# A change to a kernel

A Trainium2 kernel in Tile. Each change is traced through the code before it is run; then its result is given, and at the end why.

## The inputs

From the reference program:

~~~python
D_MODEL = 1024
BATCH = 1
SEQ = 128
DEPTH = 1
DEC_BATCH = 1
DEC_SEQ = 1024
PAST_LEN = 128
GRID_W = 64
D_INNER = 2 * D_MODEL
D_SSD = D_INNER // 2
D_CM = D_INNER - D_SSD
SSD_HEAD_DIM = 64
N_SSD_HEADS = D_SSD // SSD_HEAD_DIM
N_SSD_GROUPS = 4
D_STATE = 128
D_CONV = 5
SSD_CHUNK = 128
CM_CHUNK = 128
N_CM_HEADS = 8
CM_HEAD_DIM = D_CM // N_CM_HEADS
D_FF = 4 * D_MODEL
N_MOD = 6
EPS = 1e-6
D_XBC = D_SSD + 2 * N_SSD_GROUPS * D_STATE
D_IN_PROJ = D_SSD + D_XBC + 2 * N_SSD_HEADS + 2 * D_CM
SPLITS = (D_SSD, D_SSD + D_XBC, D_SSD + D_XBC + 2 * N_SSD_HEADS, D_SSD + D_XBC + 2 * N_SSD_HEADS + D_CM)
kernel_name = "hybrid_ssd_chunkmlp_diffusion_step"
_first_inputs = setup_inputs
_narrow_inputs = setup_inputs
~~~

The reference program's inputs, by name, type and shape:

~~~text
x_prompt: float32 [1, 128, 1024]
x_sample: float32 [1, 1024, 1024]
state_ssd: float32 [1, 1, 2, 16, 64, 128]
c: float32 [1, 1024]
c_ctx: float32 [1024]
w_ada: float32 [1, 1024, 6144]
b_ada: float32 [1, 6144]
norm1_g: float32 [1, 1024]
w_in: float32 [1, 1024, 5152]
conv_w: float32 [1, 5, 2048]
conv_b: float32 [1, 2048]
dt_bias: float32 [1, 2, 16]
A_log: float32 [1, 2, 16]
d_skip: float32 [1, 16]
ssd_norm_g: float32 [1, 1024]
cm_ln_g: float32 [1, 1024]
cm_ln_b: float32 [1, 1024]
cm_w_s: float32 [1, 8, 128, 128]
cm_b_s: float32 [1, 8, 128]
w_out: float32 [1, 2048, 1024]
norm2_g: float32 [1, 1024]
w_ff1: float32 [1, 1024, 4096]
w_ff2: float32 [1, 4096, 1024]
final_norm_g: float32 [1024]
~~~

## The kernel

This version passes the check below. Parts that the changes do not touch are left out, as marked.

~~~python
from contextlib import ExitStack
import concourse.bass as bass
import concourse.tile as tile
from concourse import mybir
from concourse.masks import make_identity
from concourse._compat import with_exitstack
F32 = mybir.dt.float32
F32R = mybir.dt.float32r
AF = mybir.ActivationFunctionType
ALU = mybir.AluOpType
AX = mybir.AxisListType
P = 128
D = 1024
KD = 8
TP = 128
TS = 1024
T = TP + TS
NT = T // P
SL = 384
NS = T // SL
NH = 16
EPS = 1e-6
DFF = 4096
NV = 352
FB = 2
NEG = -1.0e9
_COLS = [("b_ada", 48), ("norm1_g", 8), ("norm2_g", 8), ("ssd_norm_g", 8), ("final_norm_g", 8), ("conv_b", 16),
         ("cm_ln_g", 8), ("cm_ln_b", 8), ("c", 8), ("c_ctx", 8), ("d_skip", 8), ("conv_w", 80)]
NCOL = sum(n for _, n in _COLS)
N_PM = 4
LAG_CONV = 4
Y_WEIGH = 3
Y_ST1 = 1
Y_ST2 = 2
Y_FWD = 1
Y_CHUNK = 2
Y_ADA = 3
AT_ADA = 27
AT_ROW = 8
FIRST = 7
LAG_MIX = 8
LAG_DECAY = 8
AT_N = (9, 14)
M_W2 = 4
AT_C = (1, 4)
AHEAD = 1
LO_DVE = "z"
MATS_AT = (0, 4, 8)
U_AT = (0, 2, 5, 7, 8)
TB = 288
NQ = T // (2 * TB)
NB = DFF // P // 4 - 1
SLOT = ((0, 3), (1, 2))
BANK = {1: 0, 2: 0, 7: 1, 4: 1, 5: 2, 3: 2, 6: 3}
W_OF = {1: 6, 2: 0, 4: 1, 5: 2, 6: 3, 7: 4, 3: 5}
H_OF = {1: 0, 2: 1, 3: 2, 5: 3, 6: 4, 7: 5, 4: 6}
RAW = ((0,1), (1,0), (0, 1))
W0 = (((0, 2),), ((2, 3), (3, 4)), ((4, 6),), ((6, 8),))
KG = ((0, 3), (3, 6), (6, 8))
def cut(c0, c1):
    if c0 < TP < c1:
        return [(c0, TP, 0), (TP, c1, 1)]
    return [(c0, c1, int(c0 >= TP))]
def parts(s):
    return cut(s * SL, (s + 1) * SL)
def scols(s):
    return slice(s * SL, (s + 1) * SL)
def cc(c):
    return slice(c * P + 4, c * P + 4 + P) if c else slice(0, P)
@with_exitstack
def hybrid_layer(ctx, tc, i, y_out, st_out):
    nc = tc.nc
    PS = bass.MemoryType.PSUM
    PE = mybir.EngineType.PE
    cst = ctx.enter_context(tc.tile_pool(name="cst", bufs=1))
    dr = ctx.enter_context(tc.tile_pool(name="dr", bufs=1, space=bass.MemoryType.DRAM))
    held = ExitStack()
    wp = held.enter_context(tc.tile_pool(name="wp", bufs=2, reuse_waits="tile"))
    hp = held.enter_context(tc.tile_pool(name="hp", bufs=6, reuse_waits="tile"))
    pm = held.enter_context(tc.tile_pool(name="pm", bufs=N_PM, space=PS, reuse_waits="tile"))
    pq = held.enter_context(tc.tile_pool(name="pq", bufs=1, space=PS, reuse_waits="tile"))
    stack = ExitStack()
    pools = {}
    def phase(side="left", **sizes):
        nonlocal stack
        stack.close()
        stack = ExitStack()
        for nm in list(pools):
            if nm not in ("x1", "sq"):
                del pools[nm]
        for nm, n in sizes.items():
            pools[nm] = stack.enter_context(tc.tile_pool(name=nm, bufs=n, side=side, reuse_waits="tile"))
    def tl(tag, name, shape, dtype=F32):
        return pools[tag].tile([P] + list(shape), dtype, tag=tag, name=name)
    def big(name, shape, dtype=F32):
        return tl("b", name, shape, dtype)
    def med(name, shape=(SL,)):
        return tl("m", name, shape)
    def hpair(name):
        return tuple(hp.tile([P, KD, SL], F32R, tag="h", name=f"{name}{x}") for x in "hl")
    def mps(name="acc", w=SL):
        return pm.tile([P, 512], F32, tag="acc", name=name)[:, :w]
    def bank(tag, name, shape):
        return pq.tile([P] + list(shape), F32, tag=tag, name=name, bufs={"tp": 2, "S": 1, "y": 5 - N_PM}[tag])
    xT_d = dr.tile([NS, P, KD, SL], F32, name="xT_d")
    mix_d = dr.tile([P, KD, T], F32, name="mix_d")
    xc_d = [dr.tile([P, T], F32, name=f"xc_d{k}") for k in range(KD)]
    y_d = [dr.tile([P, 2, T], F32, name=f"y_d{g}") for g in range(4)]
    yz_d = [dr.tile([P, T], F32, name=f"yz_d{k}") for k in range(KD)]
    ycm_d = [dr.tile([P, T], F32, name=f"ycm_d{k}") for k in range(KD)]
    sq_d = dr.tile([P, T], F32, name="sq_d")
    arow_d = dr.tile([NT, 32, P], F32, name="arow_d")
    x1_d = dr.tile([P, KD, T], F32, name="x1_d")
    hid_d = [dr.tile([NQ, 7, P, 2, 2, TB], F32, name=f"hid_d{n}") for n in range(NB)]
    end_d = [dr.tile([2, P, T], F32, name=f"end_d{n}") for n in range(4)]
    vec = cst.tile([P, NCOL], F32, name="vec")
    nc.sync.dma_start(vec, i["vec"])
    eps_t = cst.tile([P, 1], F32, name="eps_t")
    nc.vector.memset(eps_t, EPS)
    ones = cst.tile([P, P], F32, name="ones")
    nc.vector.memset(ones, 1.0)
    ident = cst.tile([P, P], F32, name="ident")
    make_identity(nc, ident)
    off = {}
    r0 = 0
    for nm, n in _COLS:
        off[nm] = (r0, n)
        r0 += n
    def vcols(nm):
        return vec[:, off[nm][0]:off[nm][0] + off[nm][1]]
    def vcol(nm, k):
        return vec[:, off[nm][0] + k:off[nm][0] + k + 1]
    modT = cst.tile([P, 48, 2], F32, name="modT")
    gain1 = cst.tile([P, KD, 2], F32, name="gain1")
    gain2 = cst.tile([P, KD, 2], F32, name="gain2")
    g_half = cst.tile([P, KD], F32, name="g_half")
    dtr, lcol, wst, atot = (cst.tile([P, NT, 32], F32, name=nm) for nm in ("dtr", "lcol", "wst", "atot"))
    def split(hi, lo, src, lo_eng):
        nc.scalar.copy(hi, src)
        lo_eng.tensor_tensor(out=lo, in0=src, in1=hi.bitcast(F32), op=ALU.subtract)
    def wtile(src, name, tag="w", lo_eng=None):
        if tag == "w":
            raw = wp.tile([P, KD, P], F32, tag="raw", name=name + "r", bufs=2)
            hi, lo = (wp.tile([P, KD, P], F32R, tag="w", name=name + x, bufs=4) for x in "hl")
        else:
            raw = tl(tag + "r", name + "r", (KD, P))
            hi, lo = (tl(tag, name + x, (KD, P), F32R) for x in "hl")
        nc.sync.dma_start(raw, src)
        split(hi, lo, raw, lo_eng or nc.gpsimd)
        return hi, lo
    def product(ps, w, act, beside=None):
        wh, wl = w
        ah, al = act
        n = 0
        for k in range(KD):
            for a, b in ((wh, ah), (wh, al), (wl, ah)):
                nc.tensor.matmul(ps, a[:, k, :], b[:, k, :], start=n == 0, stop=n == 3 * KD - 1)
                n += 1
                if beside and n % KD == 0:
                    beside()
    def rms_factor(reds, name):
        w = reds[0].shape[-1]
        ps = mps(name + "p", w)
        for n, r in enumerate(reds):
            nc.tensor.matmul(ps, ones, r, start=n == 0, stop=n == len(reds) - 1)
        rs = med(name + "s", (w,))
        nc.scalar.activation(rs, ps, AF.Sqrt, bias=eps_t, scale=1.0 / D)
        nc.vector.reciprocal(rs, rs)
        return rs
    def modulate(xk, s, gain, sh0, hs, rs, ks=range(KD)):
        c0 = s * SL
        for a, b, v in parts(s):
            r = slice(a - c0, b - c0)
            for k in ks:
                o = med("hn")[:, :b - a]
                nc.vector.scalar_tensor_tensor(out=o, in0=xk[k][:, r], scalar=gain[:, k, v:v + 1], in1=rs[:, r],
                                               op0=ALU.mult, op1=ALU.mult)
                nc.scalar.activation(hs[0][:, k, r], o, AF.Identity, bias=modT[:, sh0 + k, v:v + 1])
                nc.vector.scalar_tensor_tensor(out=hs[1][:, k, r], in0=o, scalar=modT[:, sh0 + k, v:v + 1],
                                               in1=hs[0][:, k, r].bitcast(F32), op0=ALU.add, op1=ALU.subtract)
    phase(b=14, vg=4, m=4, xm=2, wa=2, ws=2, tab=1, cond=1, am=1)
    tab = tl("tab", "tab", (320,))
    nc.sync.dma_start(tab, i["sincos"])
    cw = cst.tile([P, 80], F32, name="cw")
    nc.vector.tensor_scalar(out=cw, in0=vcols("conv_w"), scalar1=0.5, scalar2=None, op0=ALU.mult)
    cbh = cst.tile([P, 16], F32, name="cbh")
# ... lines 187 to 190 left out
    for v, nm in ((0, "c_ctx"), (1, "c")):
        th = cst.tile([P, KD], F32, name=f"th{v}")
        nc.scalar.activation(th, vcols(nm), AF.Tanh, scale=0.5)
# ... lines 194 to 197 left out
        ps = bank("y", "adaps", (256,))
# ... lines 199 to 222 left out
    def ada(r):
        ps = bank("S", "adaps", (512,))
        for k in range(KD):
            for j2 in range(2):
                wa = tl("wa", "wa", (D,)) if j2 else wp.tile([P, D], F32, tag="raw", name="wa", bufs=2)
# ... lines 228 to 234 left out
        am = wp.tile([P, 512], F32, tag="raw", name="am", bufs=2)
# ... lines 236 to 241 left out
        for v in range(2):
            nc.vector.tensor_tensor(
                out=modT[:, 16 * r:16 * r + 16, v].rearrange("p (j q) -> p j q", q=4),
                in0=tq.rearrange("p q (j e) -> p j q e", e=32)[:, :, :, v],
                in1=vcols("b_ada")[:, 16 * r:16 * r + 16].rearrange("p (j q) -> p j q", q=4), op=ALU.add)
    def mkgain(g, sc0, nm):
        for v in range(2):
            nc.vector.scalar_tensor_tensor(out=g[:, :, v], in0=modT[:, sc0:sc0 + 8, v], scalar=1.0,
                                           in1=vcols(nm), op0=ALU.add, op1=ALU.mult)
    def place(x, k, s, eng):
        for a, b, v in parts(s):
            if v == 0:
                continue
            o = x[:, a - s * SL:b - s * SL].rearrange("p (r c) -> p r c", c=64)
            r0, r1 = (a - TP) // 64, (b - TP) // 64
            if k < 4:
                pos = tab[:, k * 16 + r0:k * 16 + r1].unsqueeze(2).to_broadcast([P, r1 - r0, 64])
            else:
                pos = tab[:, 64 * (k - 3):64 * (k - 2)].unsqueeze(1).to_broadcast([P, r1 - r0, 64])
            eng.tensor_tensor(out=o, in0=o, in1=pos, op=ALU.add)
    def square(x, acc):
        sq = med("sq")
        nc.scalar.activation(sq, x, AF.Square)
        if acc is not None:
            nc.vector.tensor_tensor(out=sq, in0=sq, in1=acc, op=ALU.add)
        return sq
    def first_norm(s):
        acc = None
        if s < 2:
            x = hp.tile([P, KD, SL], F32, tag="h", name=f"x{s}")
# ... lines 272 to 290 left out
    xk, acc = first_norm(0)
    rs = rms_factor([acc], "n")
    wv = []
    def wv_tiles(n):
        for a, b in KG:
            if n == 0 and a < 6:
                wv.append([wp.tile([P, 3, NV], F32R, tag="w", name="wv" + x, bufs=4) for x in "hl"])
            else:
                wv.append([big("wv" + x, (3, NV), F32R) for x in "hl"])
    def load_wv(n, pieces, eng=nc.gpsimd):
        for a, b in pieces:
            wh, wl = wv[3 * n + a // 3]
            r = slice(a % 3, a % 3 + b - a)
            raw = tl("wa", "vraw", (3, NV)) if RAW[n][a % len(RAW[n])] else wp.tile([P, 3, NV], F32, tag="raw", name="vraw", bufs=2)
            raw = raw[:, :b - a, :]
            d = nc.sync.dma_start(raw, i["w_v"][n, :, a:b, :])
            split(wh[:, r, :], wl[:, r, :], raw, eng)
        return d.ins
    region = ExitStack()
    region.enter_context(tc.manual_schedule(engines={PE}))
# ... lines 311 to 313 left out
    def spawn(gen, delay, kind=0):
        work.append([clock[0] + delay, gen, kind])
# ... lines 316 to 328 left out
    def wait_for(key):
        while key not in done:
            yield -1
    def v_products(n, k, js, pss, s):
        for j, ps in zip(js, pss):
            tt = slice(j * P, (j + 1) * P)
            a, b = h[s][0][:, k, tt], h[s][1][:, k, tt]
            wh, wl = (x[:, k % 3, :] for x in wv[3 * n + k // 3])
            for e, (x, w) in enumerate(((a, wh), (a, wl), (b, wh))):
                nc.tensor.matmul(ps[:, :NV], x, w, start=k == e == 0, stop=k == KD - 1 and e == 2)
            clock[1] += 3
            if clock[1] >= KD:
                clock[1] -= KD
                tick()
    early_ps = [[mps("vps") for _ in range(3)], [bank("S", "vps", (NV,)), bank("tp", "vps", (NV,)), mps("vps")]]
    row = cst.tile([P, 64 + NH], F32, name="row")
    todo = [(n, k) for q in range(0, KD, 2) for n in range(2) for k in (q, q + 1)]
    t = 0
    for q in range(4):
        for _ in first_ada(q):
# ... lines 349 to 362 left out
        x1 = first_norm(1)
# ... lines 364 to 370 left out
    def row_sums():
        for q in range(2):
            ps = bank("tp", "rps", (4, P))
            nc.tensor.matmul(ps, ones, wsT[:, 4 * q:4 * q + 4, :], start=True, stop=True)
            for j in range(4):
                k = 4 * q + j
                nc.vector.scalar_tensor_tensor(out=bsb[:, k, :], in0=ps[:, j, :], scalar=vcol("cm_ln_b", k),
                                               in1=bsb[:, k, :], op0=ALU.mult, op1=ALU.add)
            yield 3
    def x_stores():
        for s, x in ((0, xk), (1, x1[0])):
            for k in range(KD):
                nc.sync.dma_start(xT_d[s, :, k, :], x[k])
    def next_norm(s, xk, acc):
        rs = rms_factor([acc], "n")
        modulate(xk, s, gain1, 0, h[s], rs)
        yield 1
    def later_ada():
        yield from ada(1)
        yield from ada(2)
        mkgain(gain2, 32, "norm2_g")
    def mix(s, vgs):
        mv = wp.tile([P, 3, 2], F32, tag="mv", name="mv")
        for j in range(3):
            st6 = wp.tile([P, 2, 6], F32, tag="st6", name="st6")
# ... lines 396 to 398 left out
        rstd = wp.tile([P, 3], F32, tag="rstd", name="rstd")
# ... lines 400 to 420 left out
        A, t0, t1, t2 = (x.rearrange("p c h -> p (c h)") for x in (dtr, wst, atot, lcol))
# ... lines 422 to 445 left out
        def dirs(t, d):
            return t.rearrange("p c (g d e) -> p (c g) d e", d=2, e=4)[:, :, d, :]
# ... lines 448 to 452 left out
        ps = bank("y", "tps", (NT, 32))
        nc.tensor.matmul(ps, ones, atot, start=True, stop=True)
# ... lines 455 to 461 left out
        for c0 in range(0, NT, 3):
# ... lines 463 to 503 left out
    first = []
# ... lines 505 to 509 left out
    phase(xtm=1, mask=1, st=6, M=3, xw=1, xs=6, hf=2, yo=2, cb=1, H=2, B=2, cv=4, xp=2, m=2)
# ... lines 511 to 518 left out
    def conv(kind, g, m, xp):
        acc = tl("cv", "cv", (1156,))
# ... lines 521 to 528 left out
        G = groups[g]
# ... lines 530 to 535 left out
        else:
# ... lines 537 to 539 left out
            if m % 2:
                spawn(scan(g, G), LAG_CONV + 1, 1)
    def totm(src, put, gap):
        for c0 in range(0, NT, 4):
            n = min(4, NT - c0)
            ps = bank("tp", "tmp", (4, P))
            for c in range(n):
                nc.tensor.transpose(ps[:, c, :], src[:, cc(c0 + c)], ident)
            put(c0, c0 + n, ps[:, :n, :])
            yield gap
    def b_tail(G, g):
        if g:
            yield from wait_for(("states", g - 1))
        G.Bh, G.Bl = (tl("B", "B" + x, (NT, P), F32R) for x in "hl")
        def put(a, b, ps):
            nc.scalar.copy(G.Bh[:, a:b, :], ps)
            nc.vector.tensor_tensor(out=G.Bl[:, a:b, :], in0=ps, in1=G.Bh[:, a:b, :].bitcast(F32), op=ALU.subtract)
        yield from totm(G.BT, put, 1)
    def c_tail(G, g):
        if g:
            yield from wait_for(("scan", g - 1))
        G.cb = tl("cb", "cb", (NT, P))
        for c0 in range(0, NT, 4):
            n = min(4, NT - c0)
            ps = bank("tp", "cbp", (4, P))
            for c in range(n):
                nc.tensor.matmul(ps[:, c, :], G.BT[:, cc(c0 + c)], G.CT[:, cc(c0 + c)], start=True, stop=True)
            nc.scalar.copy(G.cb[:, c0:c0 + n, :], ps[:, :n, :])
            yield 1
    def x_tail(G, g, e, src):
        if g:
            yield from wait_for(("scan", g - 1))
        if G.xtm is None:
            G.xtm = tl("xtm", "xtm", (NT, 256))
        def put(a, b, ps):
            nc.scalar.copy(G.xtm[:, a:b, e * P:(e + 1) * P], ps)
        yield from totm(src, put, 1)
        G.n_x += 1
        if G.n_x == 2:
            done.add(("x", g))
    def heads(t):
        return t.rearrange("p (h q) -> p h q", q=64)
    def scan(g, G):
        def wcol(t, c, d):
            a = 8 * g + 4 * d
            return t[:, c, a:a + 4].unsqueeze(2).to_broadcast([P, 4, 64])
        yield from wait_for(("x", g))
        Ht = [tl("H", "H", (4, 256)) for _ in range(2)]
        Hb = [Ht[c // 4][:, c % 4, :] for c in range(8)]
# ... lines 589 to 591 left out
        def weigh(c, d):
            xw = tl("xw", "xw", (256,))
            nc.vector.tensor_tensor(out=heads(xw), in0=heads(G.xtm[:, c, :]), in1=wcol(wst, c, d), op=ALU.mult)
            xh, xl = (tl("xs", "xw" + x, (256,), F32R) for x in "hl")
            split(xh, xl, xw, nc.vector)
            return xh, xl
        def state(c, w, ps):
            xh, xl = w
            for n, (a, b) in enumerate(((G.Bh, xh), (G.Bh, xl), (G.Bl, xh))):
                nc.tensor.matmul(ps, a[:, c, :], b, start=n == 0, stop=n == 2)
        def decay(d, c, a, b):
            nc.gpsimd.tensor_tensor(out=heads(b), in0=heads(a), in1=wcol(atot, c, d), op=ALU.mult)
        def mats(c):
# ... lines 605 to 615 left out
            M = tl("M", "M", (4, P))
# ... lines 617 to 619 left out
        todo = [(0, 0), (0, 1)] + [(c, 1) for c in range(8, 1, -1)]
        todo += [(c, 0) for c in range(1, 8)]
        ws = [weigh(*todo[n]) for n in range(AHEAD)]
        def weighed(n):
            if n + AHEAD < len(todo):
                ws.append(weigh(*todo[n + AHEAD]))
            return ws[n]
        decay(1, 8, Hb[7], Hb[6])
        yield Y_WEIGH
        ps = None
# ... lines 630 to 687 left out
    for n, (kind, g, m) in enumerate(stream):
# ... lines 689 to 691 left out
        if kind in "BCx":
            xp = tl("xp", "xp", (1160,))
            nc.gpsimd.memset(xp[:, 0:2], 0.0)
            nc.gpsimd.memset(xp[:, 130:134], 0.0)
            nc.gpsimd.memset(xp[:, 1158:1160], 0.0)
        elif kind == "u":
            mxt = tl("xp", "mxt", (T,))
            nc.sync.dma_start(mxt, mix_d[:, g, :])
        else:
            while ("scan", max(g // 2, 2)) not in done:
                tick()
            yt = tl("xp", "yt", (T,))
# ... lines 704 to 706 left out
            nc.vector.scalar_tensor_tensor(out=yt, in0=xt, scalar=vcol("d_skip", g), in1=yt, op0=ALU.mult, op1=ALU.add)
            if sqa is None:
                sqa = tl("cv", "sqa", (T,))
        for s in range(NS):
            cs = scols(s)
            if n:
                ps = mps("ips")
                product(ps, w, h[s], tick)
            else:
                ps = first[s]
            if kind in "BCx":
                for a, b, v in parts(s):
                    o = a + 2 if v == 0 else a + 6
                    nc.scalar.copy(xp[:, o:o + b - a], ps[:, a - s * SL:b - s * SL])
            elif kind == "u":
                gu = med("gu")
                nc.scalar.activation(gu, ps, AF.Gelu_apprx_tanh)
                nc.vector.tensor_tensor(out=mxt[:, cs], in0=mxt[:, cs], in1=gu, op=ALU.mult)
            else:
                th = med("th")
                nc.scalar.activation(th, ps, AF.Tanh, scale=0.5)
                nc.vector.scalar_tensor_tensor(out=th, in0=th, scalar=1.0, in1=ps, op0=ALU.add, op1=ALU.mult)
                nc.vector.tensor_tensor(out=yt[:, cs], in0=yt[:, cs], in1=th, op=ALU.mult)
                sq = sqa[:, cs] if g == 0 else med("sq4")
                nc.scalar.activation(sq, yt[:, cs], AF.Square)
                if g:
                    nc.gpsimd.tensor_tensor(out=sqa[:, cs], in0=sqa[:, cs], in1=sq, op=ALU.add)
        if kind in "BCx":
            spawn(conv(kind, g, m, xp), 0, 2)
        elif kind == "u":
            nc.sync.dma_start(ycm_d[g], mxt)
        else:
            nc.sync.dma_start(yz_d[g], yt)
    nc.sync.dma_start(sq_d, sqa)
    region.close()
    stack.close()
    pools.clear()
    pools["sq"] = held.enter_context(tc.tile_pool(name="sq", bufs=2, reuse_waits="tile"))
    pools["x1"] = held.enter_context(tc.tile_pool(name="x1", bufs=1, reuse_waits="tile"))
    phase(a0=2, m=5, rsy=1, w2=4, w2r=2)
    x1t = tl("x1", "x1", (KD, T))
    x1 = [x1t[:, k, :] for k in range(KD)]
    for k in range(KD):
        nc.sync.dma_start(x1[k].rearrange("p (s t) -> p s t", t=SL), xT_d[:, :, k, :].rearrange("s p t -> p s t"))
    def add_scaled(ps, m, cols, g0):
        for a, b, v in cut(cols.start, cols.stop):
            nc.vector.scalar_tensor_tensor(out=x1[m][:, a:b], in0=ps[:, a - cols.start:b - cols.start],
                                           scalar=modT[:, g0 + m, v:v + 1], in1=x1[m][:, a:b], op0=ALU.mult, op1=ALU.add)
    def out_product(half, m, slices, acts, w):
        for s in slices:
            ps = mps("ops")
            product(ps, w, acts[s])
            add_scaled(ps, m, scols(s), 16)
            if half == 0:
                sumsq(s, xs1[s][m])
    def cm_acts(s, pair):
        ah, al = pair
        for k in range(KD):
            ld = med("ld")
            nc.sync.dma_start(ld, ycm_d[k][:, scols(s)])
            split(ah[:, k, :], al[:, k, :], ld, nc.vector)
        return pair
    def ssd_acts(s, pair):
        ah, al = pair
        for k in range(KD):
            ld = med("ld")
            nc.sync.dma_start(ld, yz_d[k][:, scols(s)])
            nc.gpsimd.tensor_tensor(out=ld, in0=ld, in1=rs_y[:, scols(s)], op=ALU.mult)
            nc.scalar.activation(ah[:, k, :], ld, AF.Copy, scale=g_half[:, k:k + 1])
            nc.vector.scalar_tensor_tensor(out=al[:, k, :], in0=ld, scalar=g_half[:, k:k + 1], in1=ah[:, k, :].bitcast(F32),
                                           op0=ALU.mult, op1=ALU.subtract)
        return pair
    def a0pair(name):
        return tuple(tl("a0", name + x, (KD, SL), F32R) for x in "hl")
    acts = [cm_acts(0, a0pair("c0"))]
    rs_y = tl("rsy", "rs_y", (T,))
    for s0, slices in enumerate(((0,), (1, 2))):
        for m in range(KD):
            out_product(1, m, slices, acts, wtile(i["w_out"][1, m], "wo", "w2" if m % 2 and (s0 or m > M_W2) else "w", nc.vector if m % 2 else nc.gpsimd))
            if s0 == 0 and m in AT_C:
                acts.append(cm_acts(len(acts), hpair(f"c{len(acts)}")))
                if len(acts) == NS:
                    nc.sync.dma_start(rs_y, sq_d)
            if 0 in slices and m >= KD - NS:
                s = m - KD + NS
                r = rs_y[:, scols(s)]
                ps = mps("rps")
                nc.tensor.matmul(ps, ones, r, start=True, stop=True)
                nc.scalar.activation(r, ps, AF.Sqrt, bias=eps_t, scale=0.25 / D)
                nc.vector.reciprocal(r, r)
    xs1 = [[x1[k][:, scols(s)] for k in range(KD)] for s in range(NS)]
    sums = {}
    def sumsq(key, x, eng=nc.vector):
        if key not in sums:
            sums[key] = tl("sq", "red", (x.shape[-1],))
            nc.scalar.activation(sums[key], x, AF.Square)
        else:
            sq = med("sq", (x.shape[-1],))
            nc.scalar.activation(sq, x, AF.Square)
            eng.tensor_tensor(out=sums[key], in0=sums[key], in1=sq, op=ALU.add)
    h2 = []
    def norm2(s):
        rs = rms_factor([sums[s]], "n")
        h2.append(hpair(f"h2{s}"))
        modulate(xs1[s], s, gain2, 24, h2[s], rs)
        nc.sync.dma_start(x1_d[:, :, scols(s)], x1t[:, :, scols(s)])
    acts = [ssd_acts(0, hpair("y0")), ssd_acts(1, a0pair("y1")), ssd_acts(2, hpair("y2"))]
    for s in range(NS):
        for m in range(KD):
            out_product(0, m, (s,), acts, wtile(i["w_out"][0, m], "wo", "w2" if m % 2 else "w"))
            if s and m == 0:
                norm2(s - 1)
    phase("right", r=4, rh=2, m=4)
    def ff1(f, put, after=None):
        w = wtile(i["w_ff1"][f], "w1")
        for s in range(NS):
            ps = mps("fps")
            product(ps, w, h2[s])
            put(s, ps)
            if after and s == 1:
                after()
    def to_blocks(e, R):
        def put(s, ps):
            for t in range(2 * NQ):
                a, b = max(t * TB, s * SL), min((t + 1) * TB, (s + 1) * SL)
                if a < b:
                    nc.scalar.activation(R[t // 2][:, SLOT[e][t % 2], a - t * TB:b - t * TB], ps[:, a - s * SL:b - s * SL], AF.Relu)
        return put
    def combine(R, n, q):
        b11, b21, b22, t1, t2, t3, t4 = (R[:, j, :] for j in range(7))
        nc.scalar.activation(R[:, 0:4, :], R[:, 0:4, :], AF.Square)
        for o, x, y, op in ((t3, b22, t1, ALU.subtract), (t1, t1, b11, ALU.subtract), (t2, t3, b11, ALU.add), (t4, b21, t2, ALU.subtract)):
            nc.gpsimd.tensor_tensor(out=o, in0=x, in1=y, op=op)
        rh = tl("rh", "rh", (7, TB), F32R)
        split(rh, R.bitcast(F32R), R, nc.vector)
        for z, x in enumerate((rh.bitcast(F32), R)):
            nc.sync.dma_start(hid_d[n // 2][q, :, :, n % 2, z, :].rearrange("j p t -> p j t"), x)
    for n in range(2 * NB):
        R = [tl("r", "r", (7, TB)) for _ in range(NQ)]
        for e in range(2):
            ff1(2 * n + e, to_blocks(e, R), (lambda: norm2(NS - 1)) if n == e == 0 else None)
        for q in range(NQ):
            combine(R[q], n, q)
    for n in range(4):
        fa, fh = tl("r", "fa", (T,)), tl("rh", "fh", (T,), F32R)
        ff1(4 * NB + n, lambda s, ps: nc.scalar.activation(fa[:, scols(s)], ps, AF.Relu))
        nc.scalar.activation(fa, fa, AF.Square)
        split(fh, fa.bitcast(F32R), fa, nc.vector)
        nc.sync.dma_start(end_d[n][0], fh.bitcast(F32))
        nc.sync.dma_start(end_d[n][1], fa)
    stack.close()
    held.close()
    pools.clear()
    pf = ctx.enter_context(tc.tile_pool(name="pf", bufs=2, space=PS, reuse_waits="tile"))
    phase(acc=8, wr1=2, wf1=1, x=1, fin=6, wf0=1, wr0=2, hid=17)
    acc = [[tl("acc", "acc", (7, TB)) for _ in range(NQ)] for _ in range(4)]
    def w2_blocks(kb, m):
        F = tl(f"wf{m % 2}", "wf", (2, 8, P))
        for e in range(2):
            for f, o in ((0, 6), (1, 0)):
                nc.sync.dma_start(F[:, e, o:o + 2, :], i["w_ff2"][4 * kb + 2 * e + f][:, 2 * m:2 * m + 2, :])
        a12, a22, s1, s2, s3, s4, a11, a21 = (F[:, :, j, :] for j in range(8))
        for o, x, y, op in ((s3, a11, a21, ALU.subtract), (s1, a21, a22, ALU.add), (s2, s1, a11, ALU.subtract), (s4, a12, s2, ALU.subtract)):
            nc.gpsimd.tensor_tensor(out=o, in0=x, in1=y, op=op)
        wh, wl = (tl(f"wr{m % 2}", "w2" + x, (2, 7, P), F32R) for x in "hl")
        for e in range(2):
            split(wh[:, e], wl[:, e], F[:, e, 0:7, :], nc.vector)
        return wh, wl
    def hidden(kb, q, js):
        out = {}
        for j in js:
            out[j] = tl("hid", "hid", (2, 2, TB), F32R)
            nc.sync.dma_start(out[j].bitcast(F32), hid_d[kb][q, H_OF[j]])
        return out
    def products(ps, js, w, h, first):
        for j in js:
            n = 0
            for e in range(2):
                for wz, hz in ((0, 0), (0, 1), (1, 0)):
                    nc.tensor.matmul(ps[:, BANK[j], :TB], w[wz][:, e, W_OF[j], :], h[j][:, e, hz, :], start=first and n == 0, stop=n == 5,
                                     skip_group_check=True)
                    n += 1
    def evict(o, ps, fresh):
        if fresh:
            nc.scalar.copy(o, ps)
        else:
            nc.vector.tensor_tensor(out=o, in0=o, in1=ps, op=ALU.add)
    SOLE, MORE = (1, 7, 5, 6), (2, 4, 3)
    def slot(m, t):
        return acc[m // 2][t // 2][:, ((4, 6), (5, 1))[m % 2][t % 2], :]
    def assemble(m, q):
        A = acc[m][q]
        x = tl("x", "x", (4, TB))
        nc.sync.dma_start(x.rearrange("p (e t) c -> p e (t c)", t=2), x1_d[:, 2 * m:2 * m + 2, 2 * q * TB:2 * (q + 1) * TB])
        nc.gpsimd.tensor_tensor(out=A[:, 0], in0=A[:, 0], in1=A[:, 3], op=ALU.add)
        nc.gpsimd.tensor_tensor(out=A[:, 1], in0=A[:, 1], in1=A[:, 2], op=ALU.add)
        nc.vector.tensor_tensor(out=A[:, 5:7], in0=A[:, 5:7], in1=A[:, 0:1].to_broadcast([P, 2, TB]), op=ALU.add)
        nc.vector.tensor_tensor(out=A[:, 1], in0=A[:, 1], in1=A[:, 0], op=ALU.add)
        for e in range(2):
            for t in range(2):
                o = slot(2 * m + e, 2 * q + t)
                for a, b, v in cut((2 * q + t) * TB, (2 * q + t + 1) * TB):
                    r = slice(a - (2 * q + t) * TB, b - (2 * q + t) * TB)
                    nc.vector.scalar_tensor_tensor(out=o[:, r], in0=o[:, r], scalar=modT[:, 40 + 2 * m + e, v:v + 1],
                                                   in1=x[:, 2 * e + t, r], op0=ALU.mult, op1=ALU.add)
    for kb in range(NB):
        hs = [{} for _ in range(NQ)]
        for js in (SOLE, MORE):
            for q in range(NQ):
                hs[q].update(hidden(kb, q, js))
        for m in range(4):
            w = w2_blocks(kb, m)
            pss = [pf.tile([P, 4, 512], F32, tag="u", name="ups") for _ in range(NQ)]
            for q in range(NQ):
                products(pss[q], SOLE, w, hs[q], True)
                evict(acc[m][q][:, 0:4, :], pss[q][:, 0:4, :TB], kb == 0)
            for q in range(NQ):
                products(pss[q], MORE, w, hs[q], False)
                evict(acc[m][q][:, 4:7, :], pss[q][:, 0:3, :TB], kb == 0)
            if kb == NB - 1:
                assemble(m, 0)
    ws, fs = [], []
    for n in range(4):
        fs.append([tl("hid", "f" + x, (T,), F32R) for x in "hl"])
        for z in range(2):
            nc.sync.dma_start(fs[n][z].bitcast(F32), end_d[n][z])
        raw = tl(f"wf{n % 2}", "wl", (KD, P))
        nc.sync.dma_start(raw, i["w_ff2"][4 * NB + n])
        ws.append([tl("hid", "w" + x, (KD, P), F32R) for x in "hl"])
        split(*ws[n], raw, nc.vector)
    early = (0, 2, 4)
    def final(t, c0, c1, reds):
        cols = slice(c0, c1)
        ps = pf.tile([P, 4, 512], F32, tag="u", name="nps")[:, 0, :c1 - c0]
        for n, r in enumerate(reds):
            nc.tensor.matmul(ps, ones, r[:, cols], start=n == 0, stop=n == len(reds) - 1)
        rs = tl("fin", "rs", (c1 - c0,))
        nc.scalar.activation(rs, ps, AF.Sqrt, bias=eps_t, scale=1.0 / D)
        nc.vector.reciprocal(rs, rs)
        for m in range(KD):
            x = slot(m, t)[:, cols]
            if m not in early:
                nc.vector.scalar_tensor_tensor(out=x, in0=x, scalar=vcol("final_norm_g", m), in1=rs, op0=ALU.mult, op1=ALU.mult)
            else:
                nc.gpsimd.tensor_tensor(out=x, in0=x, in1=rs, op=ALU.mult)
            nc.sync.dma_start(y_out[m, :, t * TB + c0:t * TB + c1], x)
    behind = None
    for t in range(2 * NQ):
        red = tl("fin", "red", (TB,))
        for m in range(KD):
            if m % 4 == 0:
                pst = pf.tile([P, 4, 512], F32, tag="u", name="lps")
            ps = pst[:, m % 4, :TB]
            n = 0
            for (wh, wl), (fh, fl) in zip(ws, fs):
                for a, x in ((wh, fh), (wh, fl), (wl, fh)):
                    nc.tensor.matmul(ps, a[:, m, :], x[:, t * TB:(t + 1) * TB], start=n == 0, stop=n == 11)
                    n += 1
            o = slot(m, t)
            for a, b, v in cut(t * TB, (t + 1) * TB):
                r = slice(a - t * TB, b - t * TB)
                nc.vector.scalar_tensor_tensor(out=o[:, r], in0=ps[:, r], scalar=modT[:, 40 + m, v:v + 1], in1=o[:, r],
                                               op0=ALU.mult, op1=ALU.add)
            sq = red if m == 0 else tl("fin", "sq", (TB,))
            nc.scalar.activation(sq, o, AF.Square)
            if 0 < m < KD - 1 or (m and t < 2 * NQ - 1):
                nc.gpsimd.tensor_tensor(out=red, in0=red, in1=sq, op=ALU.add)
            if m in early:
                nc.scalar.activation(o, o, AF.Copy, scale=vcol("final_norm_g", m))
            if t == 0 and m % 2 == 0:
                assemble(m // 2, 1)
            if m == 1 and t:
                final(t - 1, 0, TB, [behind])
        behind = red
    for c in range(0, TB, TB // 2):
        final(2 * NQ - 1, c, c + TB // 2, [red, sq])
    stack.close()
def _positions():
    import numpy as np
    nf = D // 4
    omega = (np.float32(1.0) / (np.float32(10000.0) ** (np.arange(nf, dtype=np.float32) / np.float32(nf)))).astype(np.float32)
    ar = np.arange(16, dtype=np.float32)[:, None] * omega
    ac = np.arange(64, dtype=np.float32)[:, None] * omega
    a = np.concatenate([np.sin(ar), np.cos(ar)], 1).astype(np.float32).T.reshape(4, P, 16)
    b = np.concatenate([np.sin(ac), np.cos(ac)], 1).astype(np.float32).T.reshape(4, P, 64)
    return np.concatenate([a.transpose(1, 0, 2).reshape(P, 64), b.transpose(1, 0, 2).reshape(P, 256)], 1)
def _layout(x):
    import numpy as np
    def fcol(a):
        return a.reshape(-1, P).T
    def wcols(w, cols):
        w = w[:, cols].reshape(KD, P, -1, P)
        return w.transpose(2, 1, 0, 3)
    def gde(a):
        return a.reshape(a.shape[:-1] + (2, 4, 4)).swapaxes(-3, -2).reshape(a.shape)
    w = {k: v[0] for k, v in x.items() if k not in ("c_ctx", "final_norm_g")}
    tok = np.concatenate([x["x_prompt"][0], x["x_sample"][0]], 0)
    vecs = {nm: fcol(x[nm] if nm in ("c_ctx", "final_norm_g") else w[nm].reshape(-1)) for nm, _ in _COLS if nm != "d_skip"}
    vecs["d_skip"] = fcol(np.repeat(w["d_skip"], 64))
    win = w["w_in"]
    wv = np.concatenate([gde(win[:, 3072:3104]), win[:, 4128:5152]], 1)
    order = np.concatenate([np.arange(1024, 3072), np.arange(3104, 4128), np.arange(0, 1024)])
    return {
        "xT": tok.reshape(NS, SL, KD, P).transpose(0, 3, 2, 1),
        "vec": np.concatenate([vecs[nm] for nm, _ in _COLS], 1),
        "rows": np.concatenate([gde(w["dt_bias"].reshape(-1)), gde(w["A_log"].reshape(-1)), w["d_skip"]])[None],
        "cm_b_s": w["cm_b_s"][None],
        "w_s": w["cm_w_s"].transpose(2, 0, 1),
        "state": w["state_ssd"][0].reshape(2, 4, 256, P).transpose(1, 3, 0, 2),
# ... lines 1016 to 1018 left out
        "w_in": wcols(win, order),
        "w_out": np.stack([wcols(w["w_out"][:D], slice(None)), wcols(w["w_out"][D:], slice(None))]),
        "w_ff1": wcols(w["w_ff1"], slice(None)),
        "w_ff2": w["w_ff2"].reshape(DFF // P, P, KD, P),
        "sincos": _positions(),
    }
_OUTS = [("y", (KD, P, T)), ("state", (4, P, 512))]
def kernel(**inputs):
# ... lines 1027 to 1033 left out
    for name, a in _layout({k: _np.asarray(v) for k, v in inputs.items()}).items():
        a = _np.ascontiguousarray(a)
        arrays[f"in_{name}_dram"] = a
        args[name] = nc.dram_tensor(f"in_{name}_dram", a.shape, _mybir.dt.from_np(a.dtype), kind="ExternalInput").ap()
    outs = [nc.dram_tensor(f"out_{nm}_dram", shape, F32, kind="ExternalOutput").ap() for nm, shape in _OUTS]
# ... lines 1039 to 1046 left out
~~~

## The check

Each version is built for the chip and then run in the instruction-level simulator with its race detector on. The run must end, and the outputs must be finite and agree with the reference within bounds. A version can fail by a data race, a semaphore race, a deadlock, NaN or inf, wrong values, a read of memory that it has not written, or a refusal by the build. The simulator fills memory that was never written with NaN and refuses most reads of bytes that still belong to an earlier tile. Tile gives a tile its slot at its first write; tiles of one tag take their slots in the order in which the code first writes them, while other ready work may be reordered; a deadlock over slots is found when the kernel is built.

## Change 1, to the kernel above

~~~diff
--- before.py
+++ after.py
@@ -51,7 +51,7 @@
 NQ = T // (2 * TB)
 NB = DFF // P // 4 - 1
 SLOT = ((0, 3), (1, 2))
-BANK = {1: 0, 2: 0, 7: 1, 4: 1, 5: 2, 3: 2, 6: 3}
+BANK = {6: 0, 1: 1, 2: 1, 5: 2, 3: 2, 7: 3, 4: 3}
 W_OF = {1: 6, 2: 0, 4: 1, 5: 2, 6: 3, 7: 4, 3: 5}
 H_OF = {1: 0, 2: 1, 3: 2, 5: 3, 6: 4, 7: 5, 4: 6}
 RAW = ((0,1), (1,0), (0, 1))
@@ -86,7 +86,7 @@
         stack.close()
         stack = ExitStack()
         for nm in list(pools):
-            if nm not in ("x1", "sq"):
+            if nm not in ("x1", "sq", "hid1"):
                 del pools[nm]
         for nm, n in sizes.items():
             pools[nm] = stack.enter_context(tc.tile_pool(name=nm, bufs=n, side=side, reuse_waits="tile"))
@@ -112,7 +112,7 @@
     arow_d = dr.tile([NT, 32, P], F32, name="arow_d")
     x1_d = dr.tile([P, KD, T], F32, name="x1_d")
     hid_d = [dr.tile([NQ, 7, P, 2, 2, TB], F32, name=f"hid_d{n}") for n in range(NB)]
-    end_d = [dr.tile([2, P, T], F32, name=f"end_d{n}") for n in range(4)]
+    end_d = [[dr.tile([P, 2, 2, TB], F32, name=f"end_d{t}{n}") for n in range(2)] for t in range(2 * NQ)]
     vec = cst.tile([P, NCOL], F32, name="vec")
     nc.sync.dma_start(vec, i["vec"])
     eps_t = cst.tile([P, 1], F32, name="eps_t")
@@ -742,10 +742,9 @@
     stack.close()
     pools.clear()
     pools["sq"] = held.enter_context(tc.tile_pool(name="sq", bufs=2, reuse_waits="tile"))
-    pools["x1"] = held.enter_context(tc.tile_pool(name="x1", bufs=1, reuse_waits="tile"))
+    pools["x1"] = ctx.enter_context(tc.tile_pool(name="x1", bufs=KD, side="right", reuse_waits="tile"))
     phase(a0=2, m=5, rsy=1, w2=4, w2r=2)
-    x1t = tl("x1", "x1", (KD, T))
-    x1 = [x1t[:, k, :] for k in range(KD)]
+    x1 = [tl("x1", "x1", (T,)) for k in range(KD)]
     for k in range(KD):
         nc.sync.dma_start(x1[k].rearrange("p (s t) -> p s t", t=SL), xT_d[:, :, k, :].rearrange("s p t -> p s t"))
     def add_scaled(ps, m, cols, g0):
@@ -809,14 +808,17 @@
         rs = rms_factor([sums[s]], "n")
         h2.append(hpair(f"h2{s}"))
         modulate(xs1[s], s, gain2, 24, h2[s], rs)
-        nc.sync.dma_start(x1_d[:, :, scols(s)], x1t[:, :, scols(s)])
+        for k in range(KD):
+            nc.sync.dma_start(x1_d[:, k, scols(s)], x1[k][:, scols(s)])
     acts = [ssd_acts(0, hpair("y0")), ssd_acts(1, a0pair("y1")), ssd_acts(2, hpair("y2"))]
     for s in range(NS):
         for m in range(KD):
             out_product(0, m, (s,), acts, wtile(i["w_out"][0, m], "wo", "w2" if m % 2 else "w"))
             if s and m == 0:
                 norm2(s - 1)
-    phase("right", r=4, rh=2, m=4)
+    phase(rh=2, m=6)
+    first = ExitStack()
+    pools["r"] = first.enter_context(tc.tile_pool(name="r", bufs=4, side="right", reuse_waits="tile"))
     def ff1(f, put, after=None):
         w = wtile(i["w_ff1"][f], "w1")
         for s in range(NS):
@@ -847,43 +849,77 @@
             ff1(2 * n + e, to_blocks(e, R), (lambda: norm2(NS - 1)) if n == e == 0 else None)
         for q in range(NQ):
             combine(R[q], n, q)
+    first.close()
+    pools["hid1"] = ctx.enter_context(tc.tile_pool(name="hid1", bufs=7, side="right", reuse_waits="tile"))
+    ring = iter(["x1"] * 8 + ["hid1"] * 7 + ["hid2"] * 2 + (["x1"] * 8 + ["hid1"] * 7 + ["hid2"] * 2) * 8)
+    def ringed(name, shape, dtype=F32R):
+        return tl(next(ring), name, shape, dtype)
+    def w2_load(kb, m, place):
+        for e in range(2):
+            for f, o in ((0, 6), (1, 0)):
+                nc.sync.dma_start(place[e][:, o:o + 2, :], i["w_ff2"][4 * kb + 2 * e + f][:, 2 * m:2 * m + 2, :])
+    def w2_combine(F):
+        a12, a22, s1, s2, s3, s4, a11, a21 = (F[..., j, :] for j in range(8))
+        for o, x, y, op in ((s3, a11, a21, ALU.subtract), (s1, a21, a22, ALU.add), (s2, s1, a11, ALU.subtract), (s4, a12, s2, ALU.subtract)):
+            nc.gpsimd.tensor_tensor(out=o, in0=x, in1=y, op=op)
+    def hidden(kb, q, js):
+        out = {}
+        for j in js:
+            out[j] = ringed("hid", (2, 2, TB))
+            nc.sync.dma_start(out[j].bitcast(F32), hid_d[kb][q, H_OF[j]])
+        return out
+    SOLE, MORE = (1, 7, 5, 6), (2, 4, 3)
+    ORDER = [(js, q) for js in (SOLE, MORE) for q in range(NQ)]
+    def first_operands():
+        F = [ringed("wf", (8, P), F32) for e in range(2)]
+        w2_load(0, 0, F)
+        hs = [{} for _ in range(NQ)]
+        for js, q in ORDER[:2]:
+            hs[q].update(hidden(0, q, js))
+        hs[0].update(hidden(0, 0, MORE[:1]))
+        w = [[None, None], [None, None]]
+        for e in range(2):
+            w2_combine(F[e])
+            w[0][e], w[1][e] = (ringed("w2" + x, (7, P)) for x in "hl")
+            split(w[0][e], w[1][e], F[e][:, 0:7, :], nc.vector)
+        return w, hs
     for n in range(4):
-        fa, fh = tl("r", "fa", (T,)), tl("rh", "fh", (T,), F32R)
-        ff1(4 * NB + n, lambda s, ps: nc.scalar.activation(fa[:, scols(s)], ps, AF.Relu))
-        nc.scalar.activation(fa, fa, AF.Square)
-        split(fh, fa.bitcast(F32R), fa, nc.vector)
-        nc.sync.dma_start(end_d[n][0], fh.bitcast(F32))
-        nc.sync.dma_start(end_d[n][1], fa)
+        def put(s, ps):
+            fa, fh = med("fa"), tl("m", "fh", (SL,), F32R)
+            nc.scalar.activation(fa, ps, AF.Relu)
+            nc.scalar.activation(fa, fa, AF.Square)
+            split(fh, fa.bitcast(F32R), fa, nc.vector)
+            for z, x in enumerate((fh.bitcast(F32), fa)):
+                for t in range(2 * NQ):
+                    a, b = max(t * TB, s * SL), min((t + 1) * TB, (s + 1) * SL)
+                    if a < b:
+                        nc.sync.dma_start(end_d[t][n // 2][:, n % 2, z, a - t * TB:b - t * TB], x[:, a - s * SL:b - s * SL])
+        ff1(4 * NB + n, put)
+        if n == 0:
+            w_first, h_first = first_operands()
     stack.close()
     held.close()
-    pools.clear()
-    pf = ctx.enter_context(tc.tile_pool(name="pf", bufs=2, space=PS, reuse_waits="tile"))
-    phase(acc=8, wr1=2, wf1=1, x=1, fin=6, wf0=1, wr0=2, hid=17)
+    for nm in list(pools):
+        if nm not in ("x1", "hid1"):
+            del pools[nm]
+    banks = ExitStack()
+    pf = banks.enter_context(tc.tile_pool(name="pf", bufs=2, space=PS, reuse_waits="tile"))
+    phase(wf1=1, wr1=2, x=1, fin=6, hid2=2, wf0=1, wr0=2, acc=8)
     acc = [[tl("acc", "acc", (7, TB)) for _ in range(NQ)] for _ in range(4)]
     def w2_blocks(kb, m):
         F = tl(f"wf{m % 2}", "wf", (2, 8, P))
-        for e in range(2):
-            for f, o in ((0, 6), (1, 0)):
-                nc.sync.dma_start(F[:, e, o:o + 2, :], i["w_ff2"][4 * kb + 2 * e + f][:, 2 * m:2 * m + 2, :])
-        a12, a22, s1, s2, s3, s4, a11, a21 = (F[:, :, j, :] for j in range(8))
-        for o, x, y, op in ((s3, a11, a21, ALU.subtract), (s1, a21, a22, ALU.add), (s2, s1, a11, ALU.subtract), (s4, a12, s2, ALU.subtract)):
-            nc.gpsimd.tensor_tensor(out=o, in0=x, in1=y, op=op)
+        w2_load(kb, m, (F[:, 0], F[:, 1]))
+        w2_combine(F)
         wh, wl = (tl(f"wr{m % 2}", "w2" + x, (2, 7, P), F32R) for x in "hl")
         for e in range(2):
             split(wh[:, e], wl[:, e], F[:, e, 0:7, :], nc.vector)
-        return wh, wl
-    def hidden(kb, q, js):
-        out = {}
-        for j in js:
-            out[j] = tl("hid", "hid", (2, 2, TB), F32R)
-            nc.sync.dma_start(out[j].bitcast(F32), hid_d[kb][q, H_OF[j]])
-        return out
+        return [[wh[:, 0], wh[:, 1]], [wl[:, 0], wl[:, 1]]]
     def products(ps, js, w, h, first):
         for j in js:
             n = 0
             for e in range(2):
                 for wz, hz in ((0, 0), (0, 1), (1, 0)):
-                    nc.tensor.matmul(ps[:, BANK[j], :TB], w[wz][:, e, W_OF[j], :], h[j][:, e, hz, :], start=first and n == 0, stop=n == 5,
+                    nc.tensor.matmul(ps[:, BANK[j], :TB], w[wz][e][:, W_OF[j], :], h[j][:, e, hz, :], start=first and n == 0, stop=n == 5,
                                      skip_group_check=True)
                     n += 1
     def evict(o, ps, fresh):
@@ -891,53 +927,71 @@
             nc.scalar.copy(o, ps)
         else:
             nc.vector.tensor_tensor(out=o, in0=o, in1=ps, op=ALU.add)
-    SOLE, MORE = (1, 7, 5, 6), (2, 4, 3)
     def slot(m, t):
-        return acc[m // 2][t // 2][:, ((4, 6), (5, 1))[m % 2][t % 2], :]
-    def assemble(m, q):
+        return acc[m // 2][t // 2][:, ((4, 5), (6, 3))[m % 2][t % 2], :]
+    def assemble(m, q, eng):
         A = acc[m][q]
         x = tl("x", "x", (4, TB))
-        nc.sync.dma_start(x.rearrange("p (e t) c -> p e (t c)", t=2), x1_d[:, 2 * m:2 * m + 2, 2 * q * TB:2 * (q + 1) * TB])
-        nc.gpsimd.tensor_tensor(out=A[:, 0], in0=A[:, 0], in1=A[:, 3], op=ALU.add)
-        nc.gpsimd.tensor_tensor(out=A[:, 1], in0=A[:, 1], in1=A[:, 2], op=ALU.add)
+        c = 2 * q * TB
+        nc.sync.dma_start(x[:, 1:3, :], x1_d[:, 2 * m, c:c + 2 * TB].rearrange("p (t c) -> p t c", t=2))
+        nc.sync.dma_start(x[:, 3, :], x1_d[:, 2 * m + 1, c:c + TB])
+        nc.sync.dma_start(x[:, 0, :], x1_d[:, 2 * m + 1, c + TB:c + 2 * TB])
+        nc.gpsimd.tensor_tensor(out=A[:, 0], in0=A[:, 0], in1=A[:, 1], op=ALU.add)
+        nc.gpsimd.tensor_tensor(out=A[:, 3], in0=A[:, 3], in1=A[:, 2], op=ALU.add)
+        yield
         nc.vector.tensor_tensor(out=A[:, 5:7], in0=A[:, 5:7], in1=A[:, 0:1].to_broadcast([P, 2, TB]), op=ALU.add)
-        nc.vector.tensor_tensor(out=A[:, 1], in0=A[:, 1], in1=A[:, 0], op=ALU.add)
+        nc.vector.tensor_tensor(out=A[:, 3], in0=A[:, 3], in1=A[:, 0], op=ALU.add)
         for e in range(2):
             for t in range(2):
-                o = slot(2 * m + e, 2 * q + t)
-                for a, b, v in cut((2 * q + t) * TB, (2 * q + t + 1) * TB):
-                    r = slice(a - (2 * q + t) * TB, b - (2 * q + t) * TB)
-                    nc.vector.scalar_tensor_tensor(out=o[:, r], in0=o[:, r], scalar=modT[:, 40 + 2 * m + e, v:v + 1],
-                                                   in1=x[:, 2 * e + t, r], op0=ALU.mult, op1=ALU.add)
+                o, t0 = slot(2 * m + e, 2 * q + t), (2 * q + t) * TB
+                for a, b, v in cut(t0, t0 + TB):
+                    r = slice(a - t0, b - t0)
+                    nc.scalar.activation(o[:, r], o[:, r], AF.Copy, scale=modT[:, 40 + 2 * m + e, v:v + 1])
+        eng.tensor_tensor(out=A[:, 3:7], in0=A[:, 3:7], in1=x, op=ALU.add)
+        yield
+    todo = []
+    def put_together(*units):
+        while todo:
+            next(todo.pop())
+        for m, q, eng in units:
+            g = assemble(m, q, eng)
+            next(g)
+            todo.insert(0, g)
     for kb in range(NB):
-        hs = [{} for _ in range(NQ)]
-        for js in (SOLE, MORE):
-            for q in range(NQ):
-                hs[q].update(hidden(kb, q, js))
+        hs = h_first if kb == 0 else [{} for _ in range(NQ)]
+        for js, q in ORDER:
+            js = [j for j in js if j not in hs[q]]
+            hs[q].update(hidden(kb, q, js))
         for m in range(4):
-            w = w2_blocks(kb, m)
+            w = w_first if kb == m == 0 else w2_blocks(kb, m)
             pss = [pf.tile([P, 4, 512], F32, tag="u", name="ups") for _ in range(NQ)]
-            for q in range(NQ):
-                products(pss[q], SOLE, w, hs[q], True)
-                evict(acc[m][q][:, 0:4, :], pss[q][:, 0:4, :TB], kb == 0)
-            for q in range(NQ):
-                products(pss[q], MORE, w, hs[q], False)
-                evict(acc[m][q][:, 4:7, :], pss[q][:, 0:3, :TB], kb == 0)
+            for js, q in ORDER:
+                products(pss[q], js, w, hs[q], js is SOLE)
+                evict(*((acc[m][q][:, 0:4, :], pss[q][:, 0:4, :TB]) if js is SOLE else (acc[m][q][:, 4:7, :], pss[q][:, 1:4, :TB])), kb == 0)
             if kb == NB - 1:
-                assemble(m, 0)
-    ws, fs = [], []
+                put_together((m, 0, nc.gpsimd))
+    put_together()
+    banks.close()
+    pl = ctx.enter_context(tc.tile_pool(name="pl", bufs=6, space=PS, reuse_waits="tile"))
+    pn = ctx.enter_context(tc.tile_pool(name="pn", bufs=2, space=PS, reuse_waits="tile"))
+    ws, fs = [], [[None, None] for t in range(2 * NQ)]
+    def f_load(t, n):
+        fs[t][n] = ringed("f", (2, 2, TB))
+        nc.sync.dma_start(fs[t][n].bitcast(F32), end_d[t][n])
     for n in range(4):
-        fs.append([tl("hid", "f" + x, (T,), F32R) for x in "hl"])
-        for z in range(2):
-            nc.sync.dma_start(fs[n][z].bitcast(F32), end_d[n][z])
         raw = tl(f"wf{n % 2}", "wl", (KD, P))
         nc.sync.dma_start(raw, i["w_ff2"][4 * NB + n])
-        ws.append([tl("hid", "w" + x, (KD, P), F32R) for x in "hl"])
+        ws.append([ringed("w" + x, (KD, P)) for x in "hl"])
         split(*ws[n], raw, nc.vector)
+        if n % 2:
+            f_load(0, n // 2)
+    for t in range(1, 2 * NQ):
+        for n in range(2):
+            f_load(t, n)
     early = (0, 2, 4)
     def final(t, c0, c1, reds):
         cols = slice(c0, c1)
-        ps = pf.tile([P, 4, 512], F32, tag="u", name="nps")[:, 0, :c1 - c0]
+        ps = pn.tile([P, 512], F32, tag="n", name="nps")[:, :c1 - c0]
         for n, r in enumerate(reds):
             nc.tensor.matmul(ps, ones, r[:, cols], start=n == 0, stop=n == len(reds) - 1)
         rs = tl("fin", "rs", (c1 - c0,))
@@ -954,14 +1008,12 @@
     for t in range(2 * NQ):
         red = tl("fin", "red", (TB,))
         for m in range(KD):
-            if m % 4 == 0:
-                pst = pf.tile([P, 4, 512], F32, tag="u", name="lps")
-            ps = pst[:, m % 4, :TB]
-            n = 0
-            for (wh, wl), (fh, fl) in zip(ws, fs):
-                for a, x in ((wh, fh), (wh, fl), (wl, fh)):
-                    nc.tensor.matmul(ps, a[:, m, :], x[:, t * TB:(t + 1) * TB], start=n == 0, stop=n == 11)
-                    n += 1
+            ps = pl.tile([P, 512], F32, tag="l", name="lps")[:, :TB]
+            k = 0
+            for n, (wh, wl) in enumerate(ws):
+                for a, z in ((wh, 0), (wh, 1), (wl, 0)):
+                    nc.tensor.matmul(ps, a[:, m, :], fs[t][n // 2][:, n % 2, z, :], start=k == 0, stop=k == 11)
+                    k += 1
             o = slot(m, t)
             for a, b, v in cut(t * TB, (t + 1) * TB):
                 r = slice(a - t * TB, b - t * TB)
@@ -973,9 +1025,11 @@
                 nc.gpsimd.tensor_tensor(out=red, in0=red, in1=sq, op=ALU.add)
             if m in early:
                 nc.scalar.activation(o, o, AF.Copy, scale=vcol("final_norm_g", m))
-            if t == 0 and m % 2 == 0:
-                assemble(m // 2, 1)
-            if m == 1 and t:
+            if t < 2 and m in (2, 6):
+                put_together((2 * t + m // 4, 1, nc.vector))
+            if t < 3 and m in (4, 7):
+                put_together()
+            if m == 3 and t:
                 final(t - 1, 0, TB, [behind])
         behind = red
     for c in range(0, TB, TB // 2):
~~~

### Trace

1. The hunks in order.
 - `BANK` renumbered, so product to PSUM bank of `u` tiles changes.
 - `phase` keeps `hid1` as well as `x1` and `sq`.
 - `end_d` becomes [4][2] DRAM tiles of (P, 2, 2, 288).
 - Pool `x1` moves to `ctx`, right side, `bufs=KD`, eight tiles of (T,); the `x1_d` stores go per k.
 - The feed-forward phase becomes `rh=2, m=6`, with `r` in its own stack `first` on the right.
 - New pool `hid1` (7), the iterator `ring`, `ringed`, `w2_load`, `w2_combine`, `hidden`, `first_operands`; the last four `ff1` calls use a new `put`.
 - `pf` goes into stack `banks`; the last phase has `hid2=2` instead of `hid=17`.
 - `products`, `slot`, `assemble` and the kb loop are rewritten; `pl` (6 banks) and `pn` (2 banks) follow.
 - The last GEMM reads `fs[t][n // 2]`; `put_together` gets new places.

2. `BANK` and the evictions. Old banks after SOLE were M1, M7, M5, M6. New ones are 0: M6, 1: M1, 2: M5, 3: M7. MORE adds M2 to bank 1, M3 to bank 2, M4 to bank 3, and evicts `pss[q][:, 1:4]`. So acc is [6, 1, 5, 7, 1+2, 5+3, 7+4], where it was [1, 7, 5, 6, 1+2, 7+4, 5+3]. Does `assemble` follow? A0 = M6+M1 and A3 = M7+M5, the old A0 and A1. `A[:, 5:7]` gains A0, then A3 gains A0. The slots (4,5),(6,3) name 1+2, 5+3, 7+4 and A3, the same four as before. The `x` rows 0..3 hold (e1,t1), (e0,t0), (e0,t1), (e1,t0), which line up with A3..A6. The algebra agrees.

3. `start` flags. In MORE, `first` is False, so no start; each bank already holds its SOLE partial sum, and bank 0 gets no MORE product. The Trainium skill says a matmul without `first_mm` adds where the written bit is set, and each SOLE product set the bits of its own bank. Accumulation is right.

4. Space in the last phase, bytes per partition. A hid slot is 2*2*288*4 = 4608 and a (T,) tile is 1152*4 = 4608.
 - Old: acc 64512, wr 2*14336, wf 2*8192, x 4608, fin 6912, hid 17*4608 = 78336; sum 199424.
 - New: the same without hid (121088), plus x1 36864, hid1 32256, hid2 9216; sum 199424. No growth.
 - Feed-forward phase: `m` grows from 4 to 6 slots of 1536, 3072 more. Known sum: wp 25344, hp 73728, sq 3072, x1 36864, rh 16128, m 9216, r 32256 = 196608. The last phase with 199424 and the same `cst` fitted, so this fits apart from a few tiny `wp` tiles. `hid1` (32256) replaces `r` (4*8064 = 32256) exactly.

5. Does each x1 slot get free before the ring takes it? The x1 tiles are last read by `norm2(2)`'s `modulate` and its stores to `x1_d`, traced in `ff1` with `n == e == 0`. `first_operands` comes after the first of the last four `ff1`. Those readers finish without needing anything from the ring, so ring draws 1..8 can proceed.

6. Count the ring in `first_operands`. `F` takes two: draws 1, 2, in `x1`. `NQ` = 1152/576 = 2, so `ORDER[:2]` is (SOLE,0), (SOLE,1). SOLE q0 (1,7,5,6) takes draws 3..6, in `x1`. SOLE q1 takes draws 7, 8 in `x1` (products 1, 7) and 9, 10 in `hid1` (5, 6). `hidden(0, 0, MORE[:1])` takes 11 (product 2, q0), `hid1`. The four `w2` tiles take 12..15, `hid1`. That fills x1 (8) and hid1 (7), with hid2 (2) left.

7. Count the rest for kb = 0. The loop filters `if j not in hs[q]`. (SOLE,0) and (SOLE,1) are empty. (MORE,0) gives [4, 3]: draws 16, 17, both `hid2`. (MORE,1) gives [2, 4, 3]: draws 18, 19, 20, and the ring now begins its second round, so all three carry tag `x1`.

8. Who frees those three x1 slots? The occupants are F0, F1, four q0 SOLE tiles and two q1 SOLE tiles. F0 and F1 are done once `split(w[0][e], w[1][e], F[e][:, 0:7, :], nc.vector)` has read them, so draws 18 and 19 get their slots. Draw 20, `h[1][3]`, needs a SOLE tile to be released. `hs` is read by `products(pss[q], js, w, hs[q], js is SOLE)` for every m in 0..3, so those six tiles stay held until the products of m = 3.

9. Does m = 3 wait for draw 20? In m = 0, `ORDER` ends with (MORE, q1), whose last j is 3: `h[j][:, e, hz, :]` with j = 3 on q = 1 reads draw 20. Its `pss[1]` cannot be evicted before that.

10. Could reordering let m = 1..3 run past it? `pf` has two slots for tag `u`, and its tiles are first written in code order: m0q0, m0q1, m1q0, m1q1, m2q0. Tile m0q1 holds one slot while it waits for `h[1][3]`. m0q0 can finish (its MORE set is draws 11, 16, 17) and pass its slot to m1q0, and m1q0 can finish and pass it to m1q1. m1q1 also needs `h[1][3]` for its MORE set. Both slots are then held, m2q0 can never be first written, and the SOLE tiles never reach their last reader in m = 3.

11. Could another slot rescue draw 20? Its tag is fixed to `x1`, and F0 and F1 are already used up. Independently of tags, the live set at m = 0's last product is 14 hidden tiles plus four `w2` tiles, 18, against 8 + 7 + 2 = 17 slots. All four `w2` tiles are read for j = 3 by the loop over `e` and `(0, 0), (0, 1), (1, 0)`. The old code kept its w2 tiles in `wr0`/`wr1`, so 17 hid slots were enough for 14. The cycle is closed: draw 20 waits for m = 3, m = 3 waits for PSUM, PSUM waits for draw 20.

12. The remaining places. `end_d` pieces: n // 2 selects the tile, n % 2 and z the rows; t and s overlaps cover all 288 columns of each t, and `f_load` reads the whole tile after both n are stored. `fs[t][n // 2][:, n % 2, z, :]` matches. `pl` and `pn` take 6 + 2 banks after `banks.close()`, eight in all. `put_together` starts each of the generators for q = 1 and runs each second half before the `slot` reads of t = 2 and 3: unit 0 at t=0 m=2, finished at m=4; unit 3 at t=1 m=6, finished at m=7. New vector, scalar and gpsimd operands there are in SBUF.

13. Weighing. Arithmetic, banks and space hold. The slot cycle in steps 7 to 11 does not depend on timing: the 20th ring tile needs an x1 slot that only later work can release, and that work needs the tile. The forecast is a deadlock over slots, expected to be found when the kernel is built.

Verdict before the run: it deadlocks (chance of passing: 4 in 100).

### Result

The version deadlocked.

~~~text
DeadlockException: Deadlock detected!
Tile hid_12653 (needed by I-12654, InstDMACopy from kernel.py::869) is waiting for a slot of tag 'x1' of pool 'x1' (bufs=8); all of that tag's slots are held by hid_12236, hid_12238, hid_12240, hid_12242, hid_12244, hid_12246, hid_12649, hid_12651.
Tile hid_13070 (needed by I-13071, InstDMACopy from kernel.py::869) is waiting for a slot of tag 'hid1' of pool 'hid1' (bufs=7); all of that tag's slots are held by hid_12248, hid_12250, hid_12252, w2h_12258, w2h_12266, w2l_12259, w2l_12267.
Tile hid_13084 (needed by I-13085, InstDMACopy from kernel.py::869) is waiting for a slot of tag 'hid2' of pool 'hid2' (bufs=2); all of that tag's slots are held by hid_12645, hid_12647.
Tile x_15553 (needed by I-15554, InstDMACopy from kernel.py::936) is waiting for a slot of tag 'x' (without tag= or offset=, a tile's tag is its name) of pool 'x' (bufs=1); all of that tag's slots are held by x_15433.
Tile wf_13193 (needed by I-13194, InstDMACopy from kernel.py::860) is waiting for a slot of tag 'wf1' of pool 'wf1' (bufs=1); all of that tag's slots are held by wf_12955.
Tile wf_13298 (needed by I-13299, InstDMACopy from kernel.py::860) is waiting for a slot of tag 'wf0' of pool 'wf0' (bufs=1); all of that tag's slots are held by wf_13088.
Tile w2h_12964 (needed by I-12966, InstTensorCopy from kernel.py::139) is waiting for a slot of tag 'wr1' of pool 'wr1' (bufs=2); all of that tag's slots are held by w2h_12754, w2l_12755.
Tile w2h_13097 (needed by I-13099, InstTensorCopy from kernel.py::139) is waiting for a slot of tag 'wr0' of pool 'wr0' (bufs=2); all of that tag's slots are held by w2h_12859, w2l_12860.
Tile ups_12865 (needed by I-12867, InstMatmult from kernel.py::922) is waiting for a slot of tag 'u' of pool 'pf' (bufs=2); all of that tag's slots are held by ups_12656, ups_12761.
If the tiles on a line above must be live at the same time, raise bufs= for their tag or give some of them another tag.
[cut]
~~~

## Trying a fix

Steps 8 to 11 found it: `hid_12653` is draw 20, the eight `x1` holders are six SOLE tiles plus draws 18 and 19, and `ups_12865` waits behind `ups_12656` and `ups_12761`. The message is cut. The repair needs an eighteenth slot: pool `x`, 4608 bytes, idle until `assemble`.

~~~diff
--- before.py
+++ after.py
@@ -866,5 +866,8 @@
         out = {}
         for j in js:
-            out[j] = ringed("hid", (2, 2, TB))
+            if (kb, q, j) == (0, NQ - 1, MORE[-1]):
+                out[j] = tl("x", "hid", (2, 2, TB), F32R)
+            else:
+                out[j] = ringed("hid", (2, 2, TB))
             nc.sync.dma_start(out[j].bitcast(F32), hid_d[kb][q, H_OF[j]])
         return out
~~~

Kb = 0 now makes 19 ring draws, and `h[1][3]` sits in `x` until m = 3, long before kb = 6 assembles. Later blocks draw 14 each from 17 slots, so each draw replaces a tile of an earlier block. The tail adds 16, 119 in all, of 153. No pool grows. The remaining risk is a race, wrong values or another slot fault that the deadlock hid; the recount shows none. Chance of passing: 85 in 100.

The patched version passed the check.

The run confirms that the build and simulation pass with `h[1][3]` of kb = 0 in pool `x`; the patched version was not run on a chip. It cures the fault: 17 hidden and weight tiles remain for the ring's 17 slots, and no memory is added. It gives up only the ring's uniform placing of that one operand. `wr0`, idle until m = 2, is another possible place for the first split weights, but `first_operands` runs before the `phase` call that opens that pool, so the split would have to move after it; no run tried this.

## Why change 1 failed

The rule: tiles that must be alive together, here at the last product of the first trip, must each have a slot, and a wrapped draw may wait only for a tile whose last reader does not wait for that draw, either directly or through another slot such as the PSUM slots of step 10. Before the change, the 17 `hid` slots had to hold only the 14 hidden tiles at once in this loop, with the `w2` tiles in `wr0` and `wr1`.

On a chip. The build stops while the instructions are being ordered, so no program exists and nothing reaches a chip.

The trace in hindsight. The forecast was right. Steps 6 to 11 decided it, and the message confirms their count of draws, their holders and the stop at PSUM in step 10. Step 4's sums recount to 199424 and 196608 bytes.

No deciding step rested on left-out lines. The patched version keeps the rest of the change, so the check accepted the renumbered `BANK`, the `slot` order, `end_d` and the `put_together` places that steps 2, 3 and 12 closed, though no run tested them one by one.

To carry over. When operands are moved into a shared rotating ring of slots, count the tiles that must live together at the fullest point, here the last product of the first trip, newly moved weights included, against the slots, and check which later reader frees the slot that each wrapped draw gets.
